# A change to a kernel

A Trainium2 kernel in Tile. Each change is traced through the code before it is run; then its result is given, and at the end why.

## The inputs

From the reference program:

~~~python
D_MODEL = 1024
BATCH = 1
SEQ = 1024
DEPTH = 2
GRID_W = 64
ROPE_BASE = 10000.0
EPS = 1e-6
Q_BLOCK = 128
N_GROUPS = 4
GROUP_W = D_MODEL // N_GROUPS
MIX_W = N_GROUPS * GROUP_W
A_HEADS = 4
A_NOPE = 64
A_ROPE = 32
A_VDIM = GROUP_W // A_HEADS
A_Q_LORA = 192
A_KV_LORA = 128
A_COLS = A_Q_LORA + A_KV_LORA + A_ROPE
B_HEADS = 4
B_KV_HEADS = 2
B_HDIM = GROUP_W // B_HEADS
B_COLS = (B_HEADS + 2 * B_KV_HEADS) * B_HDIM
C_HEADS = 4
C_HDIM = GROUP_W // C_HEADS
C_NGROUPS = 2
C_STATE = 64
C_CHUNK = 128
C_XBC = GROUP_W + 2 * C_NGROUPS * C_STATE
C_COLS = GROUP_W + C_XBC + 2 * C_HEADS
D_HEADS = 4
D_HDIM = GROUP_W // D_HEADS
D_CHUNK = 64
D_QKV = 3 * GROUP_W
D_COLS = D_QKV + GROUP_W + 4 * D_HEADS
IN_COLS = A_COLS + B_COLS + C_COLS + D_COLS
CONV_W = 3
D_FF = 2816
FFN_CONV_W = 3
kernel_name = "bidir_hybrid_parallel_heads_mla_gqa_ssd_deltanet"
_drawn_inputs = setup_inputs
def setup_inputs(seed: int = 0) -> dict:
    key = jax.random.key(seed)
    ks = iter(jax.random.split(key, 40))
    nrm = lambda shape, scale: jax.random.normal(next(ks), shape, jnp.float32) * scale
    gain = lambda shape: 1.0 + nrm(shape, 0.05)
    log_a = lambda h: jnp.log(jax.random.uniform(next(ks), (DEPTH, 2, h), jnp.float32, 1.0, 16.0))
    def dt_bias(h):
        dt = jnp.exp(jax.random.uniform(next(ks), (DEPTH, 2, h), jnp.float32, math.log(1e-3), math.log(1e-1)))
        return dt + jnp.log(-jnp.expm1(-dt))
    return {
        "x": nrm((BATCH, SEQ, D_MODEL), 1.0),
        "pre_mix_norm": gain((DEPTH, D_MODEL)),
        "w_in": nrm((DEPTH, D_MODEL, IN_COLS), D_MODEL ** -0.5),
        "a_q_norm": gain((DEPTH, A_Q_LORA)),
        "a_w_uq": nrm((DEPTH, A_Q_LORA, A_HEADS * (A_NOPE + A_ROPE)), A_Q_LORA ** -0.5),
        "a_kv_norm": gain((DEPTH, A_KV_LORA)),
        "a_w_ukv": nrm((DEPTH, A_KV_LORA, A_HEADS * (A_NOPE + A_VDIM)), A_KV_LORA ** -0.5),
        "a_out_norm": gain((DEPTH, GROUP_W)),
        "b_q_norm": gain((DEPTH, B_HDIM)),
        "b_k_norm": gain((DEPTH, B_HDIM)),
        "b_out_norm": gain((DEPTH, GROUP_W)),
        "c_conv_w": nrm((DEPTH, CONV_W, C_XBC), CONV_W ** -0.5),
        "c_conv_b": nrm((DEPTH, C_XBC), 0.02),
        "c_a_log": log_a(C_HEADS),
        "c_dt_bias": dt_bias(C_HEADS),
        "c_d_skip": 1.0 + nrm((DEPTH, C_HEADS), 0.1),
        "c_out_norm": gain((DEPTH, GROUP_W)),
        "d_conv_w": nrm((DEPTH, CONV_W, D_QKV), CONV_W ** -0.5),
        "d_a_log": log_a(D_HEADS),
        "d_dt_bias": dt_bias(D_HEADS),
        "d_out_norm": gain((DEPTH, D_HDIM)),
        "w_out": nrm((DEPTH, MIX_W, D_MODEL), MIX_W ** -0.5),
        "post_mix_norm": gain((DEPTH, D_MODEL)),
        "pre_ffn_norm": gain((DEPTH, D_MODEL)),
        "f_w_in": nrm((DEPTH, D_MODEL, 2 * D_FF), D_MODEL ** -0.5),
        "f_conv_w": nrm((DEPTH, FFN_CONV_W, 2 * D_FF), FFN_CONV_W ** -0.5),
        "f_conv_b": nrm((DEPTH, 2 * D_FF), 0.02),
        "f_w_out": nrm((DEPTH, D_FF, D_MODEL), D_FF ** -0.5),
        "post_ffn_norm": gain((DEPTH, D_MODEL)),
    }
def setup_inputs(seed=0):
    import zlib
    import numpy as np
    out = dict(_drawn_inputs(seed))
    spreads = {}
    factors = {}
    for name, (base, spread) in spreads.items():
        noise = np.random.default_rng([zlib.crc32(name.encode()), seed]).standard_normal(out[name].shape)
        drawn = base * np.exp(spread * noise) if base else spread * noise
        out[name] = __import__('jax').numpy.asarray(drawn.astype(out[name].dtype))
    for name, factor in factors.items():
        out[name] = (out[name] * factor).astype(out[name].dtype)
    return out
~~~

## The kernel

This version passes the check below. Parts that the changes do not touch are left out, as marked.

~~~python
import math
from contextlib import ExitStack, contextmanager
import numpy as np
import concourse.bass as bass
import concourse.tile as tile
from concourse import mybir
from concourse.masks import make_identity
F32 = mybir.dt.float32
F32R = mybir.dt.float32r
I32 = mybir.dt.int32
BF16 = mybir.dt.bfloat16
AF = mybir.ActivationFunctionType
ALU = mybir.AluOpType
AX = mybir.AxisListType
PSUM = bass.MemoryType.PSUM
DRAM = bass.MemoryType.DRAM
EPS = 1e-6
IN_A, IN_B, IN_ZC, IN_XBC, IN_DT, IN_QKV, IN_ZD, IN_AB = 0, 352, 864, 1120, 1632, 1640, 2408, 2664
N_MASK = 8 * 128 + 2 * 64 + 2 * 64 + 64
N_ROPE = 8 * (32 + 32 + 64 + 64)
DM = 1024
L = 1024
NT = 8
NK = 8
D_FF = 2816
NFF = D_FF // 128
class Trunk:
    def __init__(self, tc, ctx):
        self.tc = tc
        self.nc = tc.nc
        self.ctx = ctx
        self.uid = 0
    def nm(self, s):
        self.uid += 1
        return f"{s}_{self.uid}"
    def pool(self, stack, name, bufs=1, **kw):
        return stack.enter_context(self.tc.tile_pool(name=name, bufs=bufs, reuse_waits="tile", **kw)
                                   if "space" not in kw else
                                   self.tc.tile_pool(name=name, bufs=bufs, **kw))
    def t(self, pool, shape, dt, tag, **kw):
        return pool.tile(shape, dt, tag=tag, name=self.nm(tag), **kw)
# ... lines 42 to 63 left out
    def load_rope_a(self):
        a = self.s2([128, 512], nm="ropeA")
        self.nc.gpsimd.dma_start(a, self.rope_src[:, 0:512])
        self.cosA = a[:, 0:256].rearrange("p (t c) -> p t c", t=8)
        self.sinA = a[:, 256:512].rearrange("p (t c) -> p t c", t=8)
    def load_rope_b(self):
        b = self.s4([128, 1024], nm="ropeB")
        self.nc.gpsimd.dma_start(b, self.rope_src[:, 512:1536])
        self.cosB = b[:, 0:512].rearrange("p (t c) -> p t c", t=8)
        self.sinB = b[:, 512:1024].rearrange("p (t c) -> p t c", t=8)
    def s4(self, shape, dt=F32, nm="s4"):
        return self.mem.tile(shape, dt, tag="s4", name=self.nm(nm), bufs=self.n4)
    def s2(self, shape, dt=F32, nm="s2"):
        return self.mem.tile(shape, dt, tag="s2", name=self.nm(nm), bufs=self.n2)
    def s1(self, shape, dt=F32, nm="s1"):
        return self.mem.tile(shape, dt, tag="s1", name=self.nm(nm), bufs=self.n1)
    @contextmanager
    def psum(self, **bufs):
        with self.tc.tile_pool(name=self.nm("ps"), bufs=1, space=PSUM, reuse_waits="tile") as pool:
            old = getattr(self, "ps", None), getattr(self, "psb", None)
            self.ps, self.psb = pool, bufs
            yield
            self.ps, self.psb = old
    def pst(self, tag, shape):
        return self.ps.tile(shape, F32, tag=tag, name=self.nm(tag), bufs=self.psb[tag])
    def p2(self, shape):
        return self.pst("p2", shape)
    def p1(self, shape):
        return self.pst("p1", shape)
    def pt(self, shape):
        return self.pst("pt", shape)
    def sc(self, shape):
        return self.pst("sc", shape)
    def split(self, hi, lo, src, eng=None):
        nc = self.nc
        nc.scalar.activation(out=hi, in_=src, func=AF.Copy)
        (eng or nc.vector).tensor_tensor(lo, src, hi.bitcast(F32), op=ALU.subtract)
# ... lines 101 to 116 left out
    def bcast_row(self, vec):
        g = self.s4([128, vec.shape[-1]], nm="gain")
        self.nc.sync.dma_start(g, vec.unsqueeze(0).to_broadcast([128, vec.shape[-1]]))
        return g
    def sumsq(self, src):
        ss = self.t(self.sml, [128, 1], F32, "ss")
        junk = self.mem.tile([128, DM], BF16, tag="s2", name=self.nm("junk"), bufs=self.n2)
        self.nc.scalar.activation(out=junk[:, :src.shape[-1]], in_=src, func=AF.Square, accum_out=ss)
        return ss
    def h_mov(self, p, k, h):
        return self.hT[p][h][k // 2][:, k % 2, :]
    def h_sta(self, p, k, i):
        return self.hT[p][i // 4][k // 2][:, k % 2, (i % 4) * 128:(i % 4 + 1) * 128]
    def prenorm(self, xt, gain):
        r = self.rstd(self.sumsq(xt), 1.0 / DM, EPS)
        hn = self.s4([128, DM], nm="hn")
        self.nc.vector.scalar_tensor_tensor(hn, xt, r, gain, op0=ALU.mult, op1=ALU.mult)
        return hn
# ... lines 135 to 167 left out
    def drain(self, gen):
        for _ in gen:
            pass
    def load_T(self, w, c0, eng=None):
        tiles = []
        for kh in range(2):
            raw = self.t(self.mem, [128, 4, 128], F32, "raw", bufs=5)
            self.nc.sync.dma_start(raw, w[kh * 512:(kh + 1) * 512, c0:c0 + 128].rearrange("(k p) c -> p k c", p=128))
            wh = self.mem.tile([128, 4, 128], F32R, tag="s2", name=self.nm("wh"), bufs=self.n2)
            wl = self.mem.tile([128, 4, 128], F32R, tag="s2", name=self.nm("wl"), bufs=self.n2)
# ... lines 178 to 190 left out
    def run_T(self, jobs, nxt, eng=None):
        prev = None
        for i, (w, c0, post) in enumerate(jobs):
            cur = nxt
            if i + 1 < len(jobs):
                nxt = self.load_T(*jobs[i + 1][:2], eng)
            pm = self.gemm_T(cur, i < 2)
            if prev:
                prev()
            prev = lambda post=post, pm=pm: post(pm)
            yield i
        prev()
        yield len(jobs)
    def ffn_first(self, l, P):
        self.ffn_w = self.load_T(P["f_w_in"][l], 0)
    def ffn(self, l, P, tail):
        nc = self.nc
        w_in, w_out = P["f_w_in"][l], P["f_w_out"][l]
        G = 2
        NG = NFF // G
# ... lines 211 to 217 left out
        def side(pm, fi):
            y = self.s4([128, L], nm="cy")
            self.conv(y, pm, *(cw[:, j, fi:fi + 1] for j in range(4)))
            return y
# ... lines 222 to 271 left out
        for i in self.run_T(jobs, self.ffn_w):
            gi, r = divmod(i, per)
            if r == 0 and gi < NG:
                for j in range(G):
                    load_out(gi * G + j)
            if r == 1 and 0 < gi < NG:
                for tk in range(NT):
                    out_tile(gi - 1, tk)
        self.drain(self.skew(NT, lambda i, _: out_tile(NG - 1, i), *tail()))
    def conv(self, y, p, w0, w1, w2, b=None):
        nc = self.nc
        n = p.shape[-1]
        if b is None:
            nc.scalar.activation(out=y, in_=p, func=AF.Copy, scale=w1)
        else:
            nc.scalar.activation(out=y, in_=p, func=AF.Identity, scale=w1, bias=b)
        nc.vector.scalar_tensor_tensor(y[:, 1:], p[:, :n - 1], w0, y[:, 1:], op0=ALU.mult, op1=ALU.add)
        nc.vector.scalar_tensor_tensor(y[:, :n - 1], p[:, 1:], w2, y[:, :n - 1], op0=ALU.mult, op1=ALU.add)
def shape_consts():
    t = np.arange(128)[:, None]
    i = np.arange(128)[None, :]
    rel = [t <= i, t >= i, t > i, t < i]
    same = (t // 64) == (i // 64)
    il = np.arange(64)[None, :]
    cols = rel + [r & same for r in rel]
    cols += [(t % 64) <= il, (t % 64) >= il]
    cols += [np.broadcast_to(t < 64, (128, 64)), np.broadcast_to(t >= 64, (128, 64)), np.ones((128, 64), bool)]
    masks = np.concatenate([np.asarray(c, np.float32) for c in cols], axis=1)
    rope = []
    for rot in (32, 64):
        row = np.repeat(np.arange(16), 64).astype(np.float32)
        col = np.tile(np.arange(64), 16).astype(np.float32)
        sec = rot // 2
        inv = np.float32(10000.0) ** (-np.arange(0, sec, 2, dtype=np.float32) / np.float32(sec))
        inv = inv.astype(np.float32)
        ar, ac = row[:, None] * inv, col[:, None] * inv
        ang = np.concatenate([ar, ar, ac, ac], axis=-1).astype(np.float32)
        sgn = np.tile(np.repeat(np.array([-1.0, 1.0], np.float32), rot // 4), 2)
        for tab in (np.cos(ang), np.sin(ang) * sgn):
            rope.append(tab.astype(np.float32).reshape(8, 128, rot).transpose(1, 0, 2).reshape(128, 8 * rot))
    return np.ascontiguousarray(masks), np.ascontiguousarray(np.concatenate(rope, axis=1))
def bc(ap, axis, n):
    ap = ap.unsqueeze(axis)
    shape = list(ap.shape)
    shape[axis] = n
    return ap.to_broadcast(shape)
class Mix(Trunk):
    def par(self, shape, tag):
        return self.mem.tile(shape, F32, tag="par_" + tag, name=self.nm(tag), bufs=1)
    def params(self, l, P):
        nc = self.nc
        ld = nc.gpsimd.dma_start
        self.cwc = self.par([128, 4, 4], "cwc")
        self.cwd = self.par([128, 3, 6], "cwd")
        for j in range(3):
            ld(self.cwc[:, j, :], P["c_conv_w"][l, j].rearrange("(f p) -> p f", p=128))
            ld(self.cwd[:, j, :], P["d_conv_w"][l, j].rearrange("(f p) -> p f", p=128))
        ld(self.cwc[:, 3, :], P["c_conv_b"][l].rearrange("(f p) -> p f", p=128))
        nc.vector.tensor_scalar(self.cwc, self.cwc, 0.5, None, op0=ALU.mult)
        nc.vector.tensor_scalar(self.cwd, self.cwd, 0.5, None, op0=ALU.mult)
        self.bias16 = self.par([128, 16], "b16")
        self.negA = self.par([128, 16], "negA")
        for t, c, d in ((self.bias16, "c_dt_bias", "d_dt_bias"), (self.negA, "c_a_log", "d_a_log")):
            for o, n in ((0, c), (8, d)):
                ld(t[:, o:o + 8], P[n][l].rearrange("d h -> (d h)").unsqueeze(0).to_broadcast([128, 8]))
        nc.scalar.activation(out=self.negA, in_=self.negA, func=AF.Exp)
        nc.vector.tensor_scalar(self.negA, self.negA, -1.0, None, op0=ALU.mult)
        self.dsk = self.par([128, 4], "dsk")
        ld(self.dsk, P["c_d_skip"][l].unsqueeze(0).to_broadcast([128, 4]))
        self.gcol = self.par([128, 3], "gcol")
        ld(self.gcol[:, 0:1], P["a_q_norm"][l, 0:128].unsqueeze(1))
        ld(self.gcol[0:64, 1:2], P["a_q_norm"][l, 128:192].unsqueeze(1))
        ld(self.gcol[:, 2:3], P["a_kv_norm"][l].unsqueeze(1))
        self.og = self.s4([128, 4, 256], nm="og")
        for i, n in enumerate(("a_out_norm", "b_out_norm", "c_out_norm")):
            ld(self.og[:, i, :], P[n][l].unsqueeze(0).to_broadcast([128, 256]))
        for h in range(4):
            ld(self.og[:, 3, h * 64:(h + 1) * 64], P["d_out_norm"][l].unsqueeze(0).to_broadcast([128, 64]))
        nc.vector.tensor_scalar(self.og[:, 3, :], self.og[:, 3, :], 0.5, None, op0=ALU.mult)
    def silu_inplace(self, y, th):
        nc = self.nc
        nc.scalar.activation(out=th, in_=y, func=AF.Tanh)
        nc.vector.scalar_tensor_tensor(y, th, 1.0, y, op0=ALU.add, op1=ALU.mult)
    def transposed(self, src, sink, n=128):
        for c in range(2):
            pt = self.pt([128, 4, 128])
            for t in range(4):
                self.nc.tensor.transpose(pt[:n, t, :], src(4 * c + t), self.ident)
            sink(c, pt[:n])
    def nat_load(self, w, pieces, eng=None):
        nc = self.nc
        n = sum(p[1] for p in pieces)
        st = 2 if n <= 256 else 1
        wt = []
        for k in range(0, NK, st):
            raw = self.t(self.mem, [128, st, 512 // st], F32, "raw", bufs=5)
            o = 0
            for c0, cn in pieces:
                nc.sync.dma_start(raw[:, :, o:o + cn], w[k * 128:(k + st) * 128, c0:c0 + cn].rearrange("(s p) c -> p s c", p=128))
                o += cn
            ww = self.s4([128, 2, st, 512 // st], F32R, "wn")
            self.split(ww[:, 0, :, :n], ww[:, 1, :, :n], raw[:, :, :n], eng)
            wt += [(ww[:, 0, s, :n], ww[:, 1, s, :n]) for s in range(st)]
        return wt
    def nat_step(self, wt, i, evac):
        n = wt[0][0].shape[-1]
        po = self.pt([128, 512])[:, :n]
        for k in range(NK):
            for a, b in ((0, 0), (0, 1), (1, 0)):
                self.nc.tensor.matmul(po, self.h_sta(a, k, i), wt[k][b], start=(k == 0 and a == 0 and b == 0), stop=(k == 7 and a == 1))
        evac(i, po)
    def begin(self, l, P):
        w = P["w_in"][l]
        dram = lambda n, s: self.dr.tile(s, F32, name=self.nm(n), tag=n)
        self.pa_d, self.pb_d, self.z_d = dram("pa_d", [L, 352]), dram("pb_d", [L, 512]), dram("z_d", [L, 512])
        self.k_d, self.v_d, self.qT_d = dram("k_d", [L, 256]), dram("v_d", [L, 256]), dram("qT_d", [2, 128, L])
        self.xs_d, self.bn_d, self.bt_d = dram("xs_d", [L, 256]), dram("bn_d", [L, 128]), dram("bt_d", [128, L])
        self.ct_d = dram("ct_d", [8, 128, 2, 128])
        self.params(l, P)
        self.gin = self.par([128, 8, 24], "gin")
        self.wA = self.nat_load(w, [(IN_A, 352), (IN_DT, 8), (IN_AB, 16)])
        self.kT, self.qT = [None, None], [None, None]
    def step_a(self, i):
        nc = self.nc
        def evac(i, po):
            e = self.s2([128, 512], nm="pa")
            nc.scalar.activation(out=e[:, :376], in_=po, func=AF.Copy)
            nc.gpsimd.tensor_copy(self.gin[:, i, :], e[:, 352:376])
            nc.sync.dma_start(self.pa_d[i * 128:(i + 1) * 128, :], e[:, :352])
        self.nat_step(self.wA, i, evac)
    def nats(self, l, P):
        nc = self.nc
        w = P["w_in"][l]
        def ev_b(i, po, o):
            e = self.s1([128, 256], nm="pb")
            nc.scalar.activation(out=e, in_=po, func=AF.Copy)
            nc.sync.dma_start(self.pb_d[i * 128:(i + 1) * 128, o:o + 256], e)
        def ev_z(i, po, o):
            th = self.s1([128, 256], nm="zth")
            nc.scalar.activation(out=th, in_=po, func=AF.Tanh, scale=0.5)
            nc.vector.scalar_tensor_tensor(th, th, 1.0, po, op0=ALU.add, op1=ALU.mult)
            nc.sync.dma_start(self.z_d[i * 128:(i + 1) * 128, o:o + 256], th)
        chunks = ((IN_B, ev_b, 0), (IN_B + 256, ev_b, 256), (IN_ZC, ev_z, 0), (IN_ZD, ev_z, 256))
        nxt = self.nat_load(w, [(chunks[0][0], 256)], nc.gpsimd)
        yield
        for j, (c0, ev, o) in enumerate(chunks):
            cur = nxt
            if j < 3:
                nxt = self.nat_load(w, [(chunks[j + 1][0], 256)], nc.gpsimd)
            for i in range(NT):
                self.nat_step(cur, i, lambda i, po: ev(i, po, o))
                yield
    def T_jobs(self, l, P):
        w = P["w_in"][l]
        jobs = []
        for typ, hp in ((1, 0), (0, 0), (1, 1), (0, 1), (2, 0), (2, 1)):
            jobs.append((w, IN_QKV + (typ * 2 + hp) * 128, lambda pm, typ=typ, hp=hp: self.d_tile(typ, hp, pm)))
        for j in (2, 3, 0, 1):
            jobs.append((w, IN_XBC + j * 128, lambda pm, j=j: self.c_tile(j, pm)))
        return jobs
    def d_tile(self, typ, hp, pm):
        nc = self.nc
        j = typ * 2 + hp
        y = self.s4([128, L], nm="dy")
        self.conv(y, pm, *(self.cwd[:, i, j:j + 1] for i in range(3)))
        th = self.s4([128, L], nm="dth")
        self.silu_inplace(y, th)
        nt = self.s4([128, 8, 128], nm="dnat")
        cols = lambda t: y[:, t * 128:(t + 1) * 128]
        dst = lambda d: d[:, hp * 128:hp * 128 + 128].rearrange("(t p) c -> p t c", p=128)
        if typ == 2:
            self.transposed(cols, lambda c, p: nc.scalar.activation(out=nt[:, 4 * c:4 * c + 4, :], in_=p, func=AF.Copy))
            nc.sync.dma_start(dst(self.v_d), nt)
            return
        def norm(c, p):
            sq = th[:, c * 512:(c + 1) * 512]
            p2 = p.rearrange("p t (h c) -> p (t h) c", h=2)
            nc.scalar.activation(out=sq.rearrange("p (a c) -> p a c", c=64), in_=p2, func=AF.Square)
            ss = self.t(self.sml, [128, 8], F32, "ss8")
            nc.vector.tensor_reduce(out=ss, in_=sq.rearrange("p (a c) -> p a c", c=64), axis=AX.X, op=ALU.add)
            r = self.rstd(ss, 1.0, 1e-6, 8)
            if typ == 0:
                nc.vector.tensor_scalar(r, r, 0.125, None, op0=ALU.mult)
            nc.vector.tensor_tensor(nt[:, 4 * c:4 * c + 4, :].rearrange("p t (h c) -> p (t h) c", h=2), p2, bc(r, 2, 64), op=ALU.mult)
        self.transposed(cols, norm)
        xT = self.s4([128, L], nm="xT")
        self.transposed(lambda t: nt[:, t, :], lambda c, p: nc.scalar.activation(
            out=xT[:, c * 512:(c + 1) * 512].rearrange("p (t c) -> p t c", t=4), in_=p, func=AF.Copy))
        if typ == 1:
            nc.sync.dma_start(dst(self.k_d), nt)
            self.kT[hp] = xT
        else:
            nc.sync.dma_start(self.qT_d[hp], xT)
            self.qT[hp] = xT
    def c_tile(self, j, pm):
        nc = self.nc
        y = self.s4([128, L], nm="cy")
        self.conv(y, pm, *(self.cwc[:, i, j:j + 1] for i in range(4)))
        th = self.s4([128, L], nm="cth")
        if j == 3:
            nc.scalar.activation(out=th, in_=y, func=AF.Tanh)
            for h in range(2):
                cs = slice(h * 512, (h + 1) * 512)
                ct = self.s4([128, 4, 2, 128], nm="CT")
                for g in range(2):
                    rows = slice(64 * g, 64 * g + 64)
                    v3 = lambda a: a[rows, cs].rearrange("p (t c) -> p t c", t=4)
                    nc.gpsimd.memset(ct[rows, :, 1 - g, :], 0.0)
                    nc.vector.scalar_tensor_tensor(ct[rows, :, g, :], v3(th), 1.0, v3(y), op0=ALU.add, op1=ALU.mult)
                nc.sync.dma_start(self.ct_d[4 * h:4 * h + 4].rearrange("t p g c -> p t g c"), ct)
            return
        self.silu_inplace(y, th)
        nt = self.s4([128, 8, 128], nm="cnat")
        self.transposed(lambda t: y[:, t * 128:(t + 1) * 128],
                        lambda c, p: nc.scalar.activation(out=nt[:, 4 * c:4 * c + 4, :], in_=p, func=AF.Copy))
        if j == 2:
            nc.sync.dma_start(self.bt_d, y)
            dst = self.bn_d
        else:
            dst = self.xs_d[:, j * 128:(j + 1) * 128]
        nc.sync.dma_start(dst.rearrange("(t p) c -> p t c", p=128), nt)
    def gates(self):
        nc = self.nc
        v = nc.vector
        x = self.s1([128, 8, 16])
        self.bt = self.par([128, 8, 8], "bt")
        src = self.gin
        v.tensor_tensor(x[:, :, 0:8], src[:, :, 0:8], bc(self.bias16[:, 0:8], 1, 8), op=ALU.add)
        v.tensor_tensor(x[:, :, 8:16], src[:, :, 16:24], bc(self.bias16[:, 8:16], 1, 8), op=ALU.add)
        nc.scalar.activation(out=self.bt, in_=src[:, :, 8:16], func=AF.Exp, scale=-1.0)
        v.tensor_scalar(self.bt, self.bt, 1.0, None, op0=ALU.add)
        v.reciprocal(self.bt, self.bt)
        m, s, q = (self.s1([128, 8, 16]) for _ in range(3))
        v.scalar_tensor_tensor(m, x, -1.0, x, op0=ALU.mult, op1=ALU.max)
        nc.scalar.activation(out=m, in_=m, func=AF.Exp, scale=-1.0)
        v.tensor_scalar(s, m, 2.0, None, op0=ALU.add)
        v.reciprocal(s, s)
        v.tensor_tensor(s, s, m, op=ALU.mult)
        v.tensor_tensor(m, s, s, op=ALU.mult)
        v.tensor_scalar(q, m, 1.0 / 17, None, op0=ALU.mult)
        for k in range(7, 0, -1):
            v.scalar_tensor_tensor(q, q, 1.0 / (2 * k + 1), m, op0=ALU.add, op1=ALU.mult)
        v.scalar_tensor_tensor(q, q, 1.0, s, op0=ALU.add, op1=ALU.mult)
        v.tensor_scalar(q, q, 2.0, None, op0=ALU.mult)
        self.dt = self.par([128, 8, 16], "dt")
        v.scalar_tensor_tensor(self.dt, x, 0.0, q, op0=ALU.max, op1=ALU.add)
        ag = self.par([128, 8, 16], "ag")
        v.tensor_tensor(ag, self.dt, bc(self.negA, 1, 8), op=ALU.mult)
        self.ag = ag
        pe = self.p1([128, 8, 8, 4])
        for kind in range(8):
            o = (kind // 4) * 8 + (kind % 2) * 4
            nc.tensor.matmul(pe[:, kind], self.mask[kind], ag[:, :, o:o + 4], start=True, stop=True)
        self.ex = self.par([128, 8, 8, 4], "ex")
        nc.scalar.activation(out=self.ex, in_=pe[:, :, :, :], func=AF.Exp)
        pg = self.p1([128, 3, 32])
        a4 = ag.rearrange("p t (k h) -> p t k h", k=4)
        for g in range(2):
            nc.tensor.matmul(pg[64 * g:64 * g + 64, 0, :], self.ones, a4[:, :, 0:2, 2 * g:2 * g + 2], start=True, stop=True)
        for hh in range(2):
            for cc in range(2):
                nc.tensor.matmul(pg[64 * hh:64 * hh + 64, 1 + cc, :], self.half[cc], a4[:, :, 2:4, hh::2], start=True, stop=True)
        ge = self.par([128, 3, 8, 2, 2], "ge")
        nc.scalar.activation(out=ge, in_=pg.rearrange("p a (t d h) -> p a t d h", t=8, d=2), func=AF.Exp)
        self.ge = ge
        gs = self.par([128, 16, 4], "gsc")
        es = self.par([128, 16, 4], "es")
        g = nc.gpsimd
        for cc in range(2):
            rows = slice(64 * cc, 64 * cc + 64)
            g.tensor_copy(es[rows, cc::2, :], self.ex[rows, 4, :, :])
            g.tensor_copy(gs[:, cc::2, 0:2], ge[:, 1 + cc, :, 0, :])
            for t in range(8):
                g.tensor_copy(es[rows, 15 - 2 * t - cc, :], self.ex[rows, 5, t, :])
                g.tensor_copy(gs[:, 15 - 2 * t - cc, 2:4], ge[:, 1 + cc, t, 1, :])
        self.gs, self.es = gs, es
    def mixer_c(self, o_d):
        nc = self.nc
        v, g = nc.vector, nc.gpsimd
        ex5 = self.ex
        Sin = [self.s4([128, 4, 2, 2, 64], nm="Sin") for _ in range(2)]
        S = lambda c, d: Sin[c // 4][:, c % 4, d]
        v.memset(S(0, 0), 0.0)
        v.memset(S(7, 1), 0.0)
        def load(c):
            xs = self.s1([128, 4, 64], nm="xs")
            nc.sync.dma_start(xs.rearrange("p h c -> p (h c)"), self.xs_d[c * 128:(c + 1) * 128, :])
            return xs
        def xc(xs, c, d):
            X = self.s1([128, 4, 64], nm="X")
            g.tensor_tensor(X, xs, bc(self.dt[:, c, 4 * d:4 * d + 4], 2, 64), op=ALU.mult)
            return X
# ... lines 564 to 571 left out
        for step in range(7):
# ... lines 573 to 575 left out
            for d, c, to in ((0, step, step + 1), (1, 7 - step, 6 - step)):
                xs, bn = cur[d]
                X = xc(xs, c, d)
# ... lines 579 to 586 left out
        def load_out(c):
            bt, cz, z = self.s1([128, 128], nm="bt"), self.s1([128, 2, 128], nm="cz"), self.s1([128, 4, 64], nm="zc")
            nc.sync.dma_start(bt, self.bt_d[:, c * 128:(c + 1) * 128])
            nc.sync.dma_start(cz, self.ct_d[c])
            nc.sync.dma_start(z.rearrange("p a b -> p (a b)"), self.z_d[c * 128:(c + 1) * 128, 0:256])
            return load(c), bt, cz, z
        nxt = load_out(0)
        for c in range(8):
# ... lines 595 to 605 left out
            for d in range(2):
                Xs.append(xc(xs, c, d))
                R = self.s2([128, 4, 128], nm="R")
# ... lines 609 to 611 left out
                E = self.s2([128, 2, 2, 128], nm="E")
# ... lines 613 to 633 left out
            v.scalar_tensor_tensor(yf, yf, r, self.og[:, 2, :], op0=ALU.mult, op1=ALU.mult)
            nc.sync.dma_start(o_d[c * 128:(c + 1) * 128, 512:768], yf)
            yield
    def d_prep(self):
        nc = self.nc
        v, g = nc.vector, nc.gpsimd
        self.ni_d = self.dr.tile([2, 8, 4, 2, 64, 64], F32, name=self.nm("ni_d"), tag="ni_d")
        self.u_d = self.dr.tile([2, 8, 4, 2, 2, 32, 32], F32, name=self.nm("u_d"), tag="u_d")
        self.x_d = self.dr.tile([2, 8, 4, 2, 32, 32], F32, name=self.nm("x_d"), tag="x_d")
        self.q_d = self.dr.tile([2, 8, 128, 256], F32, name=self.nm("q_d"), tag="q_d")
        self.kdc = self.par([128, 2, 8, 4], "kdc")
        v.tensor_tensor(self.kdc, self.ex[:, 6:8], self.bt.rearrange("p t (d h) -> p d t h", d=2), op=ALU.mult)
        for t in range(8):
            pd = self.p1([128, 2, 4, 64])
            R = self.s2([128, 2, 4, 64], nm="R")
            for d in range(2):
                g.tensor_tensor(R[:, d], bc(self.lmask[:, d], 1, 4), bc(self.ag[:, t, 8 + 4 * d:12 + 4 * d], 2, 64), op=ALU.mult)
                nc.tensor.matmul(pd[:, d], self.mask[6 + d], R[:, d], start=True, stop=True)
            E = self.s2([128, 2, 4, 64], nm="E")
            nc.scalar.activation(out=E, in_=pd, func=AF.Exp)
            for d in range(2):
                g.tensor_tensor(E[:, d], E[:, d], bc(self.lmask[:, d], 1, 4), op=ALU.mult)
                g.tensor_tensor(E[:, d], E[:, d], bc(self.bt[:, t, 4 * d:4 * d + 4], 2, 64), op=ALU.mult)
            pk = [self.p1([128, 2, 2, 64]) for _ in range(2)]
            for hp in range(2):
                for hh in range(2):
                    for cc in range(2):
                        o = t * 128 + 64 * cc
                        rows = slice(64 * hh, 64 * hh + 64)
                        for k, m in ((0, self.kT), (1, self.qT)):
                            nc.tensor.matmul(pk[hh][64 * cc:64 * cc + 64, hp, k, :], self.kT[hp][rows, o:o + 64], m[hp][rows, o:o + 64],
                                             start=True, stop=True)
            for d in range(2):
                nt, qt = self.s1([128, 4, 64], nm="Nt"), self.s1([128, 4, 64], nm="Qt")
                for k, dst in ((0, nt), (1, qt)):
                    for hh in range(2):
                        v.tensor_tensor(dst[:, hh::2, :], pk[hh][:, :, k, :], E[:, d, hh::2, :], op=ALU.mult)
                for cc in range(2):
                    nc.sync.dma_start(self.ni_d[d, t, :, cc].rearrange("h j i -> j h i"), nt[64 * cc:64 * cc + 64])
                nc.sync.dma_start(self.q_d[d, t], qt.rearrange("p a b -> p (a b)"))
            yield
    def d_inverse(self):
        nc = self.nc
        v, g = nc.vector, nc.gpsimd
        niv = self.ni_d.rearrange("d t h c (b j) (e i) -> (d t h c) b j e i", b=2, e=2)
        uv = self.u_d.rearrange("d t h c b j i -> (d t h c) b (j i)")
        xv = self.x_d.rearrange("d t h c j i -> (d t h c) (j i)")
        R, Rt = [], []
        tmp = self.s4([128, 1024], nm="itmp")
        for b in range(2):
            ni = self.s4([128, 32, 32], nm="ni")
            nc.sync.dma_start(ni, niv[:, b, :, b, :])
            nn = self.s4([128, 32, 32], nm="nn")
            nc.scalar.activation(out=nn[0:64], in_=ni[0:64], func=AF.Copy, scale=-1.0)
            nc.scalar.activation(out=nn[64:128], in_=ni[64:128].rearrange("p j i -> p i j"), func=AF.Copy, scale=-1.0)
            r = self.s4([128, 32, 32], nm="ri")
            rf = r.rearrange("p a b -> p (a b)")
            g.memset(rf, 0.0)
            g.memset(rf[:, ::33], 1.0)
            for i in range(1, 32):
                tv = tmp[:, :i * i].rearrange("p (a b) -> p a b", a=i)
                v.tensor_tensor(tv, r[:, :i, :i], bc(nn[:, :i, i], 1, i), op=ALU.mult)
                v.tensor_reduce(out=r[:, :i, i], in_=tv, axis=AX.X, op=ALU.add)
                yield
            R.append(r)
        for b in range(2):
            rt = self.s4([128, 32, 32], nm="rt")
            nc.scalar.activation(out=rt, in_=R[b].rearrange("p j i -> p i j"), func=AF.Copy)
            Rt.append(rt)
            nc.sync.dma_start(uv[0:64, b], R[b][0:64].rearrange("p j i -> p (j i)"))
            nc.sync.dma_start(uv[64:128, b], Rt[b][64:128].rearrange("p j i -> p (j i)"))
        nc.sync.dma_start(xv[0:64], Rt[0][0:64].rearrange("p j i -> p (j i)"))
        nc.sync.dma_start(xv[64:128], R[1][64:128].rearrange("p j i -> p (j i)"))
        NX, X = self.s4([128, 8, 4, 32], nm="NX"), self.s4([128, 8, 4, 32], nm="Xi")
        for d in range(2):
            for cc in range(2):
                o = cc * 64 + d * 32
                nc.sync.dma_start(NX[o:o + 32], self.ni_d[d, :, :, cc, d * 32:d * 32 + 32, (1 - d) * 32:(1 - d) * 32 + 32].rearrange("t h j i -> j (t h) i"))
                nc.sync.dma_start(X[o:o + 32], self.x_d[d, :, :, cc].rearrange("t h j i -> j t h i"))
        self.Et = [self.s1([128, 2, 4, 32], nm="Et") for _ in range(4)]
        for tp in range(4):
            pe = self.p1([128, 2, 4, 32])
            for t2 in range(2):
                t = 2 * tp + t2
                for h in range(4):
                    for d in range(2):
                        for cc in range(2):
                            ra = slice(cc * 64 + d * 32, cc * 64 + d * 32 + 32)
                            rb = slice(cc * 64 + (1 - d) * 32, cc * 64 + (1 - d) * 32 + 32)
                            nc.tensor.matmul(pe[rb, t2, h, :], NX[ra, t, h, :], X[ra, t, h, :], start=True, stop=True)
            nc.scalar.activation(out=self.Et[tp], in_=pe, func=AF.Copy)
            yield
    def d_full_inverse(self, t, d):
        nc = self.nc
        U = self.s1([128, 4, 64], nm="U")
# ... lines 729 to 744 left out
    def mixer_d(self, o_d):
# ... lines 746 to 748 left out
        def chunk_ops(t, d):
            U = self.d_full_inverse(t, d)
# ... lines 751 to 781 left out
        S = None
# ... lines 783 to 786 left out
        for s in range(16):
# ... lines 788 to 819 left out
            if s < 15:
                S = S2
            yield
            if s > 0:
                self.scan_out(Qt, Od, o_d, *outs[s - 1])
            if s < 14:
                d = s % 2
                t = s // 2 + 1
                chunk_ops(t if d == 0 else 7 - t, d)
            yield
        self.scan_out(Qt, Od, o_d, *outs[15])
        yield
    def scan_out(self, Qt, Od, o_d, s, S, vt, dc, qs):
        nc = self.nc
        v, g = nc.vector, nc.gpsimd
# ... lines 835 to 862 left out
        if s >= 8 and s % 2 == 1:
            for t in (s // 2, (15 - s) // 2):
                self.d_out(t, Od[t // 4][:, t % 4], o_d)
    def d_out(self, t, o, o_d):
        nc = self.nc
        v, g = nc.vector, nc.gpsimd
# ... lines 869 to 878 left out
        v.tensor_tensor(z, z, o, op=ALU.mult)
        nc.sync.dma_start(o_d[ck, 768:1024], z.rearrange("p a b -> p (a b)"))
    def attend(self, scale, nh, get_q, get_k, get_v, o_nat, passes, done=None):
        nc = self.nc
        v = nc.vector
        state = {}
        def scores(h, t):
# ... lines 886 to 889 left out
            K, Q = state["K"], state["Q"]
# ... lines 891 to 899 left out
        def weights(h, t, s, nm):
            p = self.s4([128, L], nm="p")
            rs = self.t(self.sml, [128, 1], F32, "rs", bufs=8)
            nc.scalar.activation(out=p, in_=s, func=AF.Exp, scale=scale, bias=nm, accum_out=rs)
            v.reciprocal(rs, rs)
            return h, t, p, rs
# ... lines 906 to 916 left out
        def product(h, t, pT, rs):
            V = get_v(h)
# ... lines 919 to 935 left out
        for i in range(nh * 8 + 3):
# ... lines 937 to 944 left out
            yield
    def group_out(self, o_nat, gi, o_d):
        nc = self.nc
        ss = self.t(self.sml, [128, 8], F32, "ss8")
# ... lines 949 to 952 left out
        for t in range(8):
            o = o_nat[t // 4][:, t % 4, :]
            nc.vector.scalar_tensor_tensor(o, o, r[:, t:t + 1], self.og[:, gi, :], op0=ALU.mult, op1=ALU.mult)
            nc.sync.dma_start(o_d[t * 128:(t + 1) * 128, gi * 256:gi * 256 + 256], o)
    def rope(self, eng, out, x, cos, sin, tmp, tmp2):
        r = x.shape[-1] // 4
# ... lines 959 to 965 left out
    def prep_b(self, l, P):
        nc = self.nc
        v, g = nc.vector, nc.gpsimd
        self.load_rope_b()
        tab = []
        for n in ("b_q_norm", "b_k_norm"):
            gr = self.t(self.mem, [128, 2, 64], F32, "gB", bufs=2)
            nc.gpsimd.dma_start(gr[:, 0, :], P[n][l].unsqueeze(0).to_broadcast([128, 64]))
            for s in range(2):
                for hf in range(2):
                    a, b = (2 * s + hf) * 16, (2 * s + 1 - hf) * 16
                    g.tensor_copy(gr[:, 1, a:a + 16], gr[:, 0, b:b + 16])
            tb = self.s4([128, 2, 8, 64], nm="tabB")
            g.tensor_tensor(tb[:, 0], self.cosB, bc(gr[:, 0, :], 1, 8), op=ALU.mult)
            g.tensor_tensor(tb[:, 1], self.sinB, bc(gr[:, 1, :], 1, 8), op=ALU.mult)
            tab.append(tb)
        V = [self.s4([128, 8, 128], F32R, "Vb") for _ in range(2)]
        kd = []
        qb_d = self.dr.tile([L, 256], F32, name=self.nm("qb_d"), tag="qb_d")
        for p in range(4):
            pb = self.s4([128, 2, 512], nm="pB")
            nc.sync.dma_start(pb, self.pb_d[p * 256:(p + 1) * 256, :].rearrange("(t p) c -> p t c", p=128))
            sq = self.s4([128, 2, 6, 64])
            nc.scalar.activation(out=sq.rearrange("p t h c -> p t (h c)"), in_=pb[:, :, :384], func=AF.Square)
            ss = self.t(self.sml, [128, 12], F32, "ss12", bufs=2)
            v.tensor_reduce(out=ss, in_=sq.rearrange("p t h c -> p (t h) c"), axis=AX.X, op=ALU.add)
            r = self.rstd(ss, 1.0 / 64, EPS, 12)
            for t2 in range(2):
                x3 = pb[:, t2, :384].rearrange("p (h c) -> p h c", h=6)
                v.tensor_tensor(x3, x3, bc(r[:, t2 * 6:t2 * 6 + 6], 2, 64), op=ALU.mult)
            kt = self.s2([128, 2, 2, 2, 64], nm="kdup")
            for tb, h0, hn in ((tab[1], 4, 2), (tab[0], 0, 4)):
                for t2 in range(2):
                    x = pb[:, t2, h0 * 64:(h0 + hn) * 64].rearrange("p (h c) -> p h c", h=hn)
                    t = 2 * p + t2
                    tmp, tmp2 = self.s1([128, hn, 64]), self.s1([128, hn, 64])
                    outs = [kt[:, t2, :, 0, :], kt[:, t2, :, 1, :]] if h0 else [x]
                    self.rope(v, outs, x, bc(tb[:, 0, t, :], 1, hn), bc(tb[:, 1, t, :], 1, hn), tmp, tmp2)
            nc.sync.dma_start(qb_d[p * 256:(p + 1) * 256, :].rearrange("(t p) c -> p t c", p=128), pb[:, :, 0:256])
            kd.append(kt)
            yield
            for j in range(2):
                self.split(V[j][:, 2 * p:2 * p + 2, 0:64], V[j][:, 2 * p:2 * p + 2, 64:128], pb[:, :, 384 + 64 * j:448 + 64 * j], g)
        kh = []
        for j in range(2):
            k = self.s4([128, 8, 128], F32R, "khl")
            def sink(c, pt):
                ks = k[:, 4 * c:4 * c + 4, :]
                nc.scalar.activation(out=ks, in_=pt, func=AF.Copy)
                v.tensor_tensor(ks[64:128], pt[64:128], ks[64:128].bitcast(F32), op=ALU.subtract)
            self.transposed(lambda t: kd[t // 2][:, t % 2, j, :, :].rearrange("p a c -> p (a c)"), sink)
            kh.append(k.rearrange("p t c -> p (t c)"))
            yield
        self.b_state = kh, V, qb_d
    def attend_b(self, tail):
        nc = self.nc
        kh, V, qb_d = self.b_state
        def get_q(h, half):
            qn = self.s2([128, 4, 2, 64], nm="qn")
            for a in range(2):
                nc.sync.dma_start(qn[:, :, a, :], qb_d[half * 512:(half + 1) * 512, h * 64:h * 64 + 64].rearrange("(t p) c -> p t c", p=128))
            pq = self.pt([128, 4, 128])
            for i in range(4):
                nc.tensor.transpose(pq[:, i, :], qn[:, i, :, :].rearrange("p a c -> p (a c)"), self.ident)
            qh, ql = self.s2([128, 512], F32R, "qh"), self.s2([128, 512], F32R, "ql")
            self.split(qh, ql, pq.rearrange("p a c -> p (a c)"))
            return qh, ql
        o_nat = [self.s4([128, 4, 256], nm="oB") for _ in range(2)]
        self.oB = {}
        def done(t):
            o = o_nat[t // 4][:, t % 4, :]
            r = self.rstd(self.sumsq(o), 1.0 / 256, EPS)
            self.oB[t] = self.s1([128, 256], nm="oBn")
            nc.vector.scalar_tensor_tensor(self.oB[t], o, r, self.og[:, 1, :], op0=ALU.mult, op1=ALU.mult)
            if t in (1, 3, 5):
                next(tail)
        yield from self.attend(0.125, 4, get_q, lambda h: (kh[h // 2],), lambda h: (lambda kt: V[h // 2][:, kt, :]), o_nat, ((0, 0), (1, 0)), done)
    def prep_a(self, l, P):
        nc = self.nc
        v, g = nc.vector, nc.gpsimd
        self.load_rope_a()
        wq = []
        for i, (r0, rn) in enumerate(((0, 128), (128, 64))):
            raw = self.t(self.mem, [128, 512], F32, "raw", bufs=5)
            nc.sync.dma_start(raw[:rn, :384], P["a_w_uq"][l, r0:r0 + rn, :])
            ww = self.s4([128, 2, 512], F32R, "wuq")
            nc.scalar.activation(out=ww[:rn, 0, :384], in_=raw[:rn, :384], func=AF.Copy, scale=self.gcol[:rn, i:i + 1])
            v.scalar_tensor_tensor(ww[:rn, 1, :384], raw[:rn, :384], self.gcol[:rn, i:i + 1], ww[:rn, 0, :384].bitcast(F32), op0=ALU.mult, op1=ALU.subtract)
            wq.append(ww[:rn])
        raw = self.t(self.mem, [128, 512], F32, "raw", bufs=5)
        nc.sync.dma_start(raw, P["a_w_ukv"][l])
        wkv = self.s4([128, 2, 512], F32R, "wukv")
        nc.scalar.activation(out=wkv[:, 0, :], in_=raw, func=AF.Copy, scale=self.gcol[:, 2:3])
        v.scalar_tensor_tensor(wkv[:, 1, :], raw, self.gcol[:, 2:3], wkv[:, 0, :].bitcast(F32), op0=ALU.mult, op1=ALU.subtract)
        ssq, ssk = self.t(self.sml, [128, 8], F32, "ss8"), self.t(self.sml, [128, 8], F32, "ss8")
        for t in range(8):
            junk = self.s1([128, 256])
            src = self.s2([128, 352], nm="pa1")
            nc.sync.dma_start(src, self.pa_d[t * 128:(t + 1) * 128, :])
            nc.scalar.activation(out=junk[:, :192], in_=src[:, 0:192], func=AF.Square, accum_out=ssq[:, t:t + 1])
            junk = self.s1([128, 256])
            nc.scalar.activation(out=junk[:, :128], in_=src[:, 192:320], func=AF.Square, accum_out=ssk[:, t:t + 1])
        rq = self.rstd(ssq, 1.0 / 192, EPS, 8)
        rk = self.rstd(ssk, 1.0 / 128, EPS, 8)
        VA = []
        qa_d = self.dr.tile([L, 4, 96], F32, name=self.nm("qa_d"), tag="qa_d")
        ka_d = self.dr.tile([L, 4, 96], F32, name=self.nm("ka_d"), tag="ka_d")
        for t in range(8):
            src = self.s2([128, 352], nm="pa2")
            nc.sync.dma_start(src, self.pa_d[t * 128:(t + 1) * 128, :])
            if t % 2 == 0:
                VA.append(self.s4([128, 2, 4, 128], F32R, "VA"))
            pl = self.pt([128, 3, 128])
            nc.tensor.transpose(pl[:, 0, :], src[:, 0:128], self.ident)
            nc.tensor.transpose(pl[:, 1, :], src[:, 192:320], self.ident)
            nc.tensor.transpose(pl[:64, 2, :], src[:, 128:192], self.ident)
            lh, ll = self.s2([128, 3, 128], F32R, "lh"), self.s2([128, 3, 128], F32R, "ll")
            self.split(lh[:, 0:2, :], ll[:, 0:2, :], pl[:, 0:2, :])
            self.split(lh[:64, 2, :], ll[:64, 2, :], pl[:64, 2, :])
            pq = self.pt([128, 384])
            for i, (a, b) in enumerate(((0, 0), (0, 1), (1, 0))):
                st = (lh, ll)[a]
                nc.tensor.matmul(pq, st[:, 0, :], wq[0][:, b, :384], start=(i == 0), stop=False)
                nc.tensor.matmul(pq, st[:64, 2, :], wq[1][:, b, :384], start=False, stop=(i == 2))
            pk = self.pt([128, 4, 128])
            for i, (a, b) in enumerate(((0, 0), (0, 1), (1, 0))):
                nc.tensor.matmul(pk, (lh, ll)[a][:, 1, :], wkv[:, b, :], start=(i == 0), stop=(i == 2))
            q = self.s2([128, 4, 96], nm="qa")
            nc.scalar.activation(out=q.rearrange("p h c -> p (h c)"), in_=pq, func=AF.Copy, scale=rq[:, t:t + 1])
            k = self.s2([128, 4, 96], nm="ka")
            nc.scalar.activation(out=k[:, :, 0:64], in_=pk[:, :, 0:64], func=AF.Copy, scale=rk[:, t:t + 1])
            V = VA[-1][:, t % 2]
            nc.scalar.activation(out=V[:, :, 0:64], in_=pk[:, :, 64:128], func=AF.Copy, scale=rk[:, t:t + 1])
            v.scalar_tensor_tensor(V[:, :, 64:128], pk[:, :, 64:128], rk[:, t:t + 1], V[:, :, 0:64].bitcast(F32), op0=ALU.mult, op1=ALU.subtract)
            tmp, tmp2 = self.s1([128, 4, 32]), self.s1([128, 4, 32])
            cos, sin = self.cosA[:, t, :], self.sinA[:, t, :]
            self.rope(v, [q[:, :, 64:96]], q[:, :, 64:96], bc(cos, 1, 4), bc(sin, 1, 4), tmp, tmp2)
            tmp = self.s1([128, 32])
            tmp2 = self.s1([128, 32])
            self.rope(g, [tmp], src[:, 320:352], cos, sin, tmp, tmp2)
            g.tensor_copy(k[:, :, 64:96], bc(tmp, 1, 4))
            nc.sync.dma_start(qa_d[t * 128:(t + 1) * 128], q)
            nc.sync.dma_start(ka_d[t * 128:(t + 1) * 128], k)
            yield
        self.a_state = VA, qa_d, ka_d
    def attend_a(self, o_d):
        nc = self.nc
        VA, qa_d, ka_d = self.a_state
        def get_q(h, half):
            qn = self.s2([128, 4, 96], nm="qn")
            nc.sync.dma_start(qn, qa_d[half * 512:(half + 1) * 512, h, :].rearrange("(t p) c -> p t c", p=128))
            pq = self.pt([128, 4, 128])
            for i in range(4):
                nc.tensor.transpose(pq[:96, i, :], qn[:, i, :], self.ident)
            qh, ql = self.s2([128, 512], F32R, "qh"), self.s2([128, 512], F32R, "ql")
            self.split(qh[:96], ql[:96], pq[:96].rearrange("p a c -> p (a c)"))
            return qh[:96], ql[:96]
        def get_k(h):
            kn = self.s4([128, 8, 96], nm="kn")
            nc.sync.dma_start(kn, ka_d[:, h, :].rearrange("(t p) c -> p t c", p=128))
            kh, kl = self.s4([128, 8, 128], F32R, "kh"), self.s4([128, 8, 128], F32R, "kl")
            self.transposed(lambda t: kn[:, t, :], lambda c, pt: self.split(kh[:96, 4 * c:4 * c + 4, :], kl[:96, 4 * c:4 * c + 4, :], pt),
                            n=96)
            return kh[:96].rearrange("p t c -> p (t c)"), kl[:96].rearrange("p t c -> p (t c)")
        o_nat = [self.s4([128, 4, 256], nm="oA") for _ in range(2)]
        yield from self.attend(96 ** -0.5, 4, get_q, get_k, lambda h: (lambda kt: VA[kt // 2][:, kt % 2, h, :]), o_nat, ((0, 0), (0, 1), (1, 0)))
        self.group_out(o_nat, 0, o_d)
    def weave(self, *streams):
        items = []
        for i, (gen, n, t0, t1) in enumerate(streams):
            items.append([t0, i, gen, (t1 - t0) / n, True])
        while items:
            it = min(items, key=lambda x: (x[0], x[1]))
            try:
                next(it[2])
                it[0] += it[3]
            except StopIteration:
                items.remove(it)
    def chain(self, *gens):
        for g in gens:
            yield from g
    def mix(self, l, P, o_d, tail):
        first = self.load_T(*self.T_jobs(l, P)[0][:2])
        self.gates()
        self.weave((self.run_T(self.T_jobs(l, P), first, self.nc.gpsimd), 11, 0, 11),
                   (self.nats(l, P), 33, 9.5, 19),
                   (self.d_prep(), 8, 4.5, 9.5),
                   (self.d_inverse(), 66, 9.6, 18),
                   (self.mixer_c(o_d), 15, 11, 19))
        att = self.chain(self.prep_a(l, P), self.attend_a(o_d), self.attend_b(tail))
        self.weave((self.mixer_d(o_d), 35, 0, 60), (att, 8 + 35 + 35, 0, 78), (self.prep_b(l, P), 6, 12, 40))
    def out_proj(self, l, P, o_d, *tail):
        nc = self.nc
        W = []
        for k in range(NK):
            ws = [self.s4([128, DM], F32R, "wo") for _ in range(2)]
            for c in range(2):
                cs = slice(c * 512, (c + 1) * 512)
                raw = self.t(self.mem, [128, 512], F32, "raw", bufs=5)
                nc.sync.dma_start(raw, P["w_out"][l, k * 128:(k + 1) * 128, cs])
                self.split(ws[0][:, cs], ws[1][:, cs], raw)
            W.append(ws)
        def load(i, _):
            op = {1: self.oB.pop(i)}
            for c in (0, 2, 3):
                op[c] = self.s1([128, 256], nm="orow")
                nc.sync.dma_start(op[c], o_d[i * 128:(i + 1) * 128, c * 256:(c + 1) * 256])
            oh, ol = [], []
            for c in range(2):
                pt = self.pt([128, 4, 128])
                for k in range(4):
                    nc.tensor.transpose(pt[:, k, :], op[c * 2 + k // 2][:, (k % 2) * 128:(k % 2) * 128 + 128], self.ident)
                for k in range(2):
                    a, b = self.s1([128, 2, 128], F32R, "oh"), self.s1([128, 2, 128], F32R, "ol")
                    self.split(a, b, pt[:, 2 * k:2 * k + 2, :])
                    oh.append(a)
                    ol.append(b)
            return oh, ol
        def product(i, st):
            oh, ol = st
            y = self.p2([128, DM])
            for c in range(2):
                cs = slice(c * 512, (c + 1) * 512)
                for k in range(NK):
                    for s, w in ((oh, 0), (oh, 1), (ol, 0)):
                        nc.tensor.matmul(y[:, cs], s[k // 2][:, k % 2, :], W[k][w][:, cs],
                                         start=(k == 0 and s is oh and w == 0), stop=(k == 7 and s is ol))
            return y
        yield from self.skew(NT, load, product, *tail)
    def run(self, P, out, layers=2):
        nc = self.nc
        tiled = lambda ap: ap.rearrange("(i p) d -> i p d", p=128)
        x_in = tiled(P["x"][0])
        gain = self.bcast_row(P["pre_mix_norm"][0])
        def first(i, _):
            xt = self.s4([128, DM], nm="x")
            nc.sync.dma_start(xt, x_in[i])
            return self.prenorm(xt, gain)
        with self.psum(p2=2, pt=2, p1=2):
            self.begin(0, P)
            self.drain(self.skew(NT, first, lambda i, hn: self.hT_tile(i, hn), lambda i, _: self.step_a(i)))
            for l in range(layers):
                self.layer(l, P, x_in, out, l == layers - 1)
                x_in = self.x_out
    def layer(self, l, P, x_in, out, last):
        tiled = lambda ap: ap.rearrange("(i p) d -> i p d", p=128)
        o_d = self.dr.tile([L, DM], F32, name=self.nm("o_d"), tag="o_d")
        x_mid = tiled(self.dr.tile([L, DM], F32, name=self.nm("x_mid"), tag="x_mid"))
        self.x_out = x_out = tiled(out[0]) if last else tiled(self.dr.tile([L, DM], F32, name=self.nm("x_nxt"), tag="x_nxt"))
        gains, held = [], []
        def flip(i, hn):
            if i < 4:
                self.hT_tile(i, hn)
            else:
                held.append((i, hn))
        def start(i, y):
            if i == 0:
                gains.extend(self.bcast_row(P[n][l]) for n in ("post_mix_norm", "pre_ffn_norm"))
            return self.postnorm(i, y, x_in, gains[0], x_mid, True)
        tail = self.out_proj(l, P, o_d, start, lambda i, xr: self.prenorm(xr, gains[1]), flip)
        self.mix(l, P, o_d, tail)
        self.drain(tail)
        self.ffn_first(l, P)
        for i, hn in held:
            self.hT_tile(i, hn)
        def end():
            gp = self.bcast_row(P["post_ffn_norm"][l])
            st = [lambda i, y: self.postnorm(i, y, x_mid, gp, x_out)]
            if not last:
                gn = self.bcast_row(P["pre_mix_norm"][l + 1])
                self.begin(l + 1, P)
                st += [lambda i, xr: self.prenorm(xr, gn), lambda i, hn: self.hT_tile(i, hn), lambda i, _: self.step_a(i)]
            return st
        self.ffn(l, P, end)
def trunk_kernel(tc, out, masks, rope, **params):
    with ExitStack() as ctx:
        m = Mix(tc, ctx)
        m.setup()
        m.load_consts(masks, rope)
        m.run(params, out)
_NAMES = ["x", "pre_mix_norm", "w_in", "a_q_norm", "a_w_uq", "a_kv_norm", "a_w_ukv", "a_out_norm",
          "b_q_norm", "b_k_norm", "b_out_norm", "c_conv_w", "c_conv_b", "c_a_log", "c_dt_bias", "c_d_skip",
          "c_out_norm", "d_conv_w", "d_a_log", "d_dt_bias", "d_out_norm", "w_out", "post_mix_norm",
          "pre_ffn_norm", "f_w_in", "f_conv_w", "f_conv_b", "f_w_out", "post_ffn_norm"]
def kernel(**inputs):
    import concourse.bacc as _bacc
    from concourse.bass_utils import run_bass_kernel_spmd as _run
    nc = _bacc.Bacc("TRN2", target_bir_lowering=False, num_devices=1)
    masks, rope = shape_consts()
    arrays, aps = {}, {}
    for name in _NAMES + ["masks", "rope"]:
        a = np.ascontiguousarray({"masks": masks, "rope": rope}[name] if name in ("masks", "rope") else inputs[name])
        arrays[f"in_{name}_dram"] = a
        aps[name] = nc.dram_tensor(f"in_{name}_dram", a.shape, mybir.dt.from_np(a.dtype), kind="ExternalInput").ap()
    out = nc.dram_tensor("out_0_dram", (1, L, DM), F32, kind="ExternalOutput").ap()
    with tile.TileContext(nc) as tc:
        trunk_kernel(tc, out, **aps)
    r = _run(nc, [arrays], core_ids=[0])
    return r.results[0]["out_0_dram"]
~~~

## The check

Each version is built for the chip and then run in the instruction-level simulator with its race detector on. The run must end, and the outputs must be finite and agree with the reference within bounds. A version can fail by a data race, a semaphore race, a deadlock, NaN or inf, wrong values, a read of memory that it has not written, or a refusal by the build. The simulator fills memory that was never written with NaN and refuses most reads of bytes that still belong to an earlier tile. Tile gives a tile its slot at its first write; tiles of one tag take their slots in the order in which the code first writes them, while other ready work may be reordered; a deadlock over slots is found when the kernel is built.

## Change 1, to the kernel above

~~~diff
--- before.py
+++ after.py
@@ -411,7 +411,7 @@
             nc.scalar.activation(out=th, in_=po, func=AF.Tanh, scale=0.5)
             nc.vector.scalar_tensor_tensor(th, th, 1.0, po, op0=ALU.add, op1=ALU.mult)
             nc.sync.dma_start(self.z_d[i * 128:(i + 1) * 128, o:o + 256], th)
-        chunks = ((IN_B, ev_b, 0), (IN_B + 256, ev_b, 256), (IN_ZC, ev_z, 0), (IN_ZD, ev_z, 256))
+        chunks = ((IN_ZC, ev_z, 0), (IN_ZD, ev_z, 256), (IN_B, ev_b, 0), (IN_B + 256, ev_b, 256))
         nxt = self.nat_load(w, [(chunks[0][0], 256)], nc.gpsimd)
         yield
         for j, (c0, ev, o) in enumerate(chunks):
@@ -1150,10 +1150,9 @@
         self.weave((self.run_T(self.T_jobs(l, P), first, self.nc.gpsimd), 11, 0, 11),
                    (self.nats(l, P), 33, 9.5, 19),
                    (self.d_prep(), 8, 4.5, 9.5),
-                   (self.d_inverse(), 66, 9.6, 18),
-                   (self.mixer_c(o_d), 15, 11, 19))
-        att = self.chain(self.prep_a(l, P), self.attend_a(o_d), self.attend_b(tail))
-        self.weave((self.mixer_d(o_d), 35, 0, 60), (att, 8 + 35 + 35, 0, 78), (self.prep_b(l, P), 6, 12, 40))
+                   (self.mixer_c(o_d), 15, 10.5, 19))
+        att = self.chain(self.attend_a(o_d), self.attend_b(tail))
+        self.weave((self.prep_a(l, P), 8, 0, 14), (self.d_inverse(), 66, 0, 14), (self.mixer_d(o_d), 35, 15, 70), (att, 35 + 35, 15, 88), (self.prep_b(l, P), 6, 25, 45))
     def out_proj(self, l, P, o_d, *tail):
         nc = self.nc
         W = []
~~~

### Trace

1. The diff, hunk by hunk.
- Hunk 1: `nats` emits the two `z_d` chunks before the two `pb_d` chunks; tags `s1`, `pt`, `raw`, `s4` and shapes stay the same.
- Hunk 2: `d_inverse` leaves the first weave; `mixer_c` starts at 10.5 instead of 11. `prep_a` leaves the `att` chain and runs beside `d_inverse` over 0 to 14 of the second weave; `mixer_d` and `att` start at 15, `prep_b` at 25. Touched, among others: `bt_d`, `bn_d`, `ct_d`, `xs_d`, `z_d`, `pb_d`, `self.Et`, `self.a_state`, `self.b_state`.

2. When does `run_T` emit each post? Step is 11/11 = 1. The call at time i emits `gemm_T` of job i and `prev()`, the post of job i-1. The call at 10 runs the final `prev()`, post 9. Jobs 0 to 5 are `d_tile`; jobs 6 to 9 are `c_tile` with j = 2, 3, 0, 1. So `bt_d` and `bn_d` are stored at 7, `ct_d` at 8, `xs_d[:, 0:128]` at 9, `xs_d[:, 128:256]` at 10.

3. Does `mixer_c` at 10.5 read `xs_d` too early? Its first call comes at 10.5, after time 10. `load(c)` reads `self.xs_d[c * 128:(c + 1) * 128, :]`, whose last writer, `nc.sync.dma_start(dst.rearrange(...), nt)` of `c_tile(1)`, is already emitted, so Tile records a read-after-write edge. Half a time unit of margin remains.

4. Does `mixer_c` read `z_d` after `ev_z` writes it? `nats` step is 9.5/33 = 0.288; call k comes at 9.5 + 0.288k. Call 0 is the first weight load. Calls 1 to 8 now write `z_d[i*128:..., 0:256]`, tile i at 9.79 + 0.288i, ending at 11.80. `mixer_c` step is 8.5/15 = 0.567. The yields of the seven-step loop are left out. With 7 + 8 = 15 calls, `load_out(0)` falls at call 7, time 14.47. Even with no yield in the state loop, a one-ahead prefetch would give `load_out(c+1)` at 10.5 + 0.567c against a write at 10.08 + 0.288c: 10.5 after 10.08 for c = 0, 12.2 after 10.94 for c = 3, 13.9 after 11.80 for c = 6. The write always leads, and earlier than in the old order.

5. `pb_d` is now written last, calls 17 to 32, up to 18.7. Its reader is `prep_b` (`nc.sync.dma_start(pb, self.pb_d[...])`), in the second weave, and `while items:` drains every generator before the first weave returns. `z_d[:, 256:512]` likewise precedes `d_out`.

6. `d_inverse` reads `ni_d`, written by `d_prep` in the first weave, hence complete. It has 31 + 31 + 4 = 66 yields, step 14/66 = 0.212; the closing call lands near 14.0. `self.Et`, `u_d` and `x_d` are all emitted before `mixer_d` first runs at 15. `d_full_inverse` is partly left out, but nothing of it is emitted before 15.

7. `self.a_state` is assigned after the eighth yield of `prep_a`. Step is 14/8 = 1.75, calls 0 to 7 fall at 0 to 12.25, and call 8 at 14.0 runs `self.a_state = VA, qa_d, ka_d`. `attend_a` unpacks it at 15, one unit later. `gcol` and `pa_d` come from `begin` and `step_a`, earlier still.

8. `self.b_state`: `prep_b` has 4 + 2 = 6 yields, step 20/6 = 3.33, assignment at call 6, time 45. `att` step is 73/70 = 1.043; `attend_a` yields `nh * 8 + 3` = 35 times, so `attend_b` begins at call 35, time 51.5, after 45.

9. Does `out_proj` load `o_d` before `mixer_d` stores it? `done` calls `next(tail)` at t = 1, 3, 5, presumably in the last head; the call site is left out. That is at least call 35 + 25 = 60, time 77.6. `mixer_d` step is 55/35 = 1.571; its last `scan_out` is call 34, time 68.4. The margin is about 9 units; the old order had 64 + against 58.

10. PSUM under `p2=2, pt=2, p1=2`. `prep_a` takes three `pt` tiles per trip: `pl`, `pq`, `pk`. `pk` needs the slot of `pl`, whose readers, the two `split` calls, are emitted before it. `d_inverse` takes one `p1` tile `pe` per trip and evacuates it before its yield. The tags differ, and no tile crosses a yield.

11. Slot pressure on `s4`, `s2`, `s1`. Over 0 to 14 the live `s4` tiles are `og`, `wq` (2), `wkv`, `VA` (up to 4), `tmp`, `ni`, `nn`, `R` (2), `Rt` (2), `NX`, `X`: about 15 at the peak, since `ni`, `nn` and `tmp` die before `NX` is written. The first weave loses the `d_inverse` tiles. The four `Et` tiles no longer span `mixer_c`. `prep_b` still overlaps `attend_a` and `mixer_d`, now at phases 25 to 45. `n4`, `n2`, `n1` are set in `setup`, which is left out, so no total can be formed. Pool sizes are unchanged, hence no SBUF growth.

12. Weighing. No instruction, operand or shape is added; only emission order moves. Every moved read follows its writer in emission order, and Tile generates the waits. The riskiest new accesses are the `xs_d` load at 10.5, closed by the final `prev()` of `run_T` at 10, and the `a_state` read at 15, closed by the assignment at 14. The remaining risk is a slot deadlock at build time, which the printed lines do not show. The forecast is a pass.

Verdict before the run: it passes the check (chance of passing: 73 in 100).

### Result

The version passed the check.

## Why change 1 passed

A near version produced NaN or inf:

~~~text
NonfiniteError: z_d_8_83 has 32768 nan elements, 100%
~~~

From that version to this one:

~~~diff
--- before.py
+++ after.py
@@ -412,5 +412,5 @@
             nc.vector.scalar_tensor_tensor(th, th, 1.0, po, op0=ALU.add, op1=ALU.mult)
             nc.sync.dma_start(self.z_d[i * 128:(i + 1) * 128, o:o + 256], th)
-        chunks = ((IN_B, ev_b, 0), (IN_B + 256, ev_b, 256), (IN_ZC, ev_z, 0), (IN_ZD, ev_z, 256))
+        chunks = ((IN_ZC, ev_z, 0), (IN_ZD, ev_z, 256), (IN_B, ev_b, 0), (IN_B + 256, ev_b, 256))
         nxt = self.nat_load(w, [(chunks[0][0], 256)], nc.gpsimd)
         yield
~~~

The rule comes from the code: `weave` fixes emission order, and a read of a DRAM tile emitted before its write gets unwritten bytes. The exposed read is `self.z_d[c * 128:(c + 1) * 128, 0:256]` in `load_out`, written by `ev_z` in `nats`.

`nats` call k falls at 9.5 + 0.288k. With `(IN_ZC, ev_z, 0)` third, row tile i is stored at call 17 + i: tile 0 at 14.39, tile 1 at 14.68. `mixer_c` starting at 10.5 steps 0.567, so call 7 falls at 14.47. If the state loop yields once per step and the `c` loop prefetches one ahead (both left out; `nxt = load_out(0)` suggests it), that call loads tile 1 before its store. The message fits: 32768 = 128 × 256 elements of `z_d`, all NaN, likely tile 1.

The original kernel had the same chunk order. Its start at 11 with step 0.533 put call 7 at 14.73, just after 14.68.

The `chunks` line that puts `(IN_ZC, ev_z, 0)` first moves those stores to calls 1 to 8, times 9.79 to 11.80, ahead of every `load_out`. `pb_d`, now written last, is read in `prep_b`, after the first weave has drained. A chip run: not run.

The trace in hindsight. The forecast was right. Step 4 decided it and its numbers hold, but it did not test the old chunk order against the 10.5 start, so step 12 left `z_d` out of its riskiest accesses.

Step 9 is false in "the old order had 64 +": the same count gives call 8 + 35 + 25 = 68 at step 1, time 68, against 58.

Step 4 guessed the left-out yields and prefetch, with a bound that covers both cases. Step 9 rested on the left-out call site of `done`. Step 11 could form no slot total; the result settles that no slot deadlock arose at build.

To carry over. When a change shifts a generator's start or step in a hand-timed interleave like `weave`, recompute per tile the emission time of each DRAM scratch store against its first load, one-ahead prefetches included. Test whether an accompanying reorder of the producer is what restores the margin.
